# A change to a kernel

A Trainium2 kernel in raw Bass. Each change is traced through the code before it is run; then its result is given, and at the end why.

## The inputs

From the reference program:

~~~python
D_MODEL = 1024
BATCH = 1
SEQ = 1024
DEPTH = 1
RET_HEADS = 4
RET_DK = 128
RET_DV = 256
RET_CHUNK = 128
NSA_HEADS = 8
NSA_KV_GROUPS = 2
NSA_GROUP_HEADS = NSA_HEADS // NSA_KV_GROUPS
NSA_DK = 64
CMP_BLOCK = 32
CMP_STRIDE = 16
CMP_HIDDEN = 256
SEL_BLOCK = 64
SEL_TOPK = 8
WINDOW = 512
D_FF = 2816
CONV_W = 3
EPS = 1e-6
NEG = -1e30
FORCE = 1e9
IN_SIZES = (RET_HEADS * RET_DK, RET_HEADS * RET_DK, RET_HEADS * RET_DV, RET_HEADS * RET_DV,
            NSA_HEADS * NSA_DK,
            NSA_KV_GROUPS * NSA_DK, NSA_KV_GROUPS * NSA_DK, NSA_KV_GROUPS * NSA_DK,
            NSA_KV_GROUPS * NSA_DK, NSA_KV_GROUPS * NSA_DK, NSA_KV_GROUPS * NSA_DK,
            3 * NSA_HEADS, D_MODEL, D_MODEL)
N_IN = sum(IN_SIZES)
_first_inputs = first_inputs
_narrow_inputs = first_inputs
D_MIX = D_MODEL
D_RWKV = D_MIX // 2
D_S5 = D_MIX - D_RWKV
RWKV_HEAD = 64
N_RWKV_HEADS = D_RWKV // RWKV_HEAD
LORA_W = 64
LORA_A = 64
LORA_G = 128
S5_CH = 16
S5_STATE = 64
def setup_inputs(seed=0):
    out = dict(first_inputs(seed))
    for name, value in second_inputs(seed + 1).items():
        if name != "x":
            out[name + "_2"] = value
    return out
def setup_inputs(seed=0):
    import zlib
    import numpy as np
    out = dict(_drawn_inputs(seed))
    spreads = {}
    factors = {'cmp_b1_v': 3.581,
     'b_ada_2': 8.0,
     'rw_w2_2': 8.0,
     'rw_a0_2': 8.0,
     'rw_a2_2': 4.957,
     'rw_k_k_2': 23.07,
     'rw_k_a_2': 7.902,
     'rw_lnx_w_2': 32.166,
     'rw_lnx_b_2': 200.0,
     's5_a_re_2': 64.0,
     's5_a_im_2': 64.0,
     's5_log_dt_2': 64.0,
     's5_b_re_2': 64.0,
     's5_b_im_2': 64.0,
     's5_c_re_2': 64.0,
     's5_c_im_2': 64.0,
     's5_b_glu_2': 28.746,
     's5_gain_2': 24.631}
    for name, (base, spread) in spreads.items():
        noise = np.random.default_rng([zlib.crc32(name.encode()), seed]).standard_normal(out[name].shape)
        drawn = base * np.exp(spread * noise) if base else spread * noise
        out[name] = __import__('jax').numpy.asarray(drawn.astype(out[name].dtype))
    for name, factor in factors.items():
        out[name] = (out[name] * factor).astype(out[name].dtype)
    return out
~~~

## The kernel

This version passes the check below. Parts that the changes do not touch are left out, as marked.

~~~python
from contextlib import ExitStack, contextmanager
import numpy as np
import concourse.bass as bass
from concourse import mybir
P = 128
F32 = mybir.dt.float32
F32R = mybir.dt.float32r
ACT = mybir.ActivationFunctionType
ALU = mybir.AluOpType
AX = mybir.AxisListType.X
S = 1024
D = 1024
KD = D // P
NT = S // P
HALF = 512
NH = S // HALF
# ... lines 17 to 19 left out
KCR, VCR, KS, VS, KW, VW, GA, GB, GATE = 28, 29, 30, 31, 32, 33, 34, 42, 50
N_PROJ = 51
# ... lines 22 to 27 left out
N_BLK, SEL_K = 16, 8
N_KROWS = N_BLK + 2
WINDOW = 512
NEG = -1e30
FORCE = 1e9
N_PROJ2 = 18
ZR, ZK, ZV, ZLO, ZG, UU = 0, 4, 8, 12, 13, 14
S5_G, S5_P, S5_C = 32, 64, 16
GP = S5_G // 2
STEP = 8
NCK = S // STEP
KB = 1024
ARENA = 17 * KB
NORM_AT = 176
# ... lines 42 to 58 stand in the diff
    def do(self, ins):
        self.n += 1
        ins.then_inc(self.sem, 1)
# ... lines 62 to 67 left out
def both(names):
    return " ".join(f"{n}{b}" for n in names.split() for b in range(2)) + " "
def repeat(eng, n, body, between=None):
# ... lines 71 to 78 left out
def pairs(eng, n, body, between=None):
    def both_parities(p):
        for b in range(2):
            body(p, b)
# ... lines 83 to 94 stand in the diff
    ready_units = 0 if first is None else 1
# ... lines 96 to 102 stand in the diff
        @block.sync
# ... lines 104 to 139 left out
def three_pass(nc, acc, w_hi, w_lo, hi, lo, k_tiles, w_cols=slice(0, P), ready=None):
# ... lines 141 to 146 left out
def tile_products(nc, acc, w_hi, w_lo, hi, lo, k, k_tiles, w_cols=slice(0, P), halves=NH):
# ... lines 148 to 156 left out
PRM = {}
# ... lines 158 to 163 left out
ADA = 256
# ... lines 165 to 174 left out
        self.nc, self.env, self.ins = nc, env, ins
# ... lines 176 to 244 left out
                nc.vector.tensor_tensor(self.mid[i % 2][:, k, :], normed[g], gain, ALU.mult).then_inc(s["mid_done"], 1)
# ... lines 246 to 293 left out
RMS_SEMS = "squared0 squared1 summed total root_done diag_done root_turned row_done rstd_done norm_step hi_done lo_done first_low mid_done modulated "
def rms_programs(nc, mem, env, block, s, tot, name, at, tails, act_middle=None, ready_sums=None):
# ... lines 296 to 328 left out
        steps = Steps(dve, s["norm_step"])
# ... lines 330 to 349 left out
class SplitNorm:
    pool_unit = 1
    def __init__(self, nc, mem, env, name, gain=None, scale=None, shift=None, sums=None):
        self.nc, self.mem, self.env, self.name, self.gain, self.scale, self.shift = nc, mem, env, name, gain, scale, shift
        self.sums = sums
    def programs(self, block, s, tot, at, act_middle=None):
# ... lines 356 to 375 left out
                        nc.vector.tensor_tensor(mid[k % 2][:], xT[:, k, :], rstd, ALU.mult).then_inc(s["mid_done"], 1)
# ... lines 377 to 381 left out
    def first_low(self, dve):
        nc, hi, lo = self.nc, self.env["hi"], self.env["lo"]
        dve.wait_ge(self.s["hi_done"], 1)
        nc.vector.tensor_tensor(lo[:, 0, :], self.mid[0][:], hi[:, 0, :], ALU.subtract).then_inc(self.s["first_low"], 1)
        dve.wait_ge(self.s["first_low"], 1)
    def pool_part(self, pool):
        nc, hi, lo = self.nc, self.env["hi"], self.env["lo"]
        for k in range(1, KD):
            pool.wait_ge(self.s["hi_done"], k + 1)
            nc.gpsimd.tensor_tensor(lo[:, k, :], self.mid[k % 2][:], hi[:, k, :], ALU.subtract).then_inc(self.s["lo_done"], 1)
    def ready(self, pe, k):
        if k == 0:
            pe.wait_ge(self.s["first_low"], 1)
# ... lines 395 to 400 stand in the diff
        gain, scale, shift, name = self.gain, self.scale, self.shift, self.name
# ... lines 402 to 405 left out
        first, second = compact[:, 0:NT], compact[:, NT:2 * NT]
# ... lines 407 to 437 left out
                nc.vector.tensor_scalar(c, c, 1.0, None, ALU.add).then_inc(s["ada_ready"], 1)
            steps = Steps(dve, s["norm_step"])
# ... lines 440 to 456 left out
def norm_out(nc, mem, env, name, gain, out, sums):
# ... lines 458 to 460 left out
    rows = [mem.at(f"{name}_rows{i}", 128 + 4 * i, [P, D]) for i in range(NT)]
# ... lines 462 to 468 stand in the diff
            for i in range(NT):
                last = nc.tensor.matmul(tot[:, i:i + 1], sums[:, i * P:(i + 1) * P], ones[:, 0:1], start=True, stop=True)
            last.then_inc(s["total"], 1)
            pe.wait_ge(s["gains_ready"], KD)
# ... lines 473 to 482 left out
                nc.vector.tensor_scalar(diag[k][:], ident[:], prm[:, gain + k:gain + k + 1], None, ALU.mult).then_inc(s["gains_ready"], 1)
            steps = Steps(dve, s["norm_step"])
# ... lines 485 to 509 left out
def residual_gemm(nc, mem, env, name, weight, rhs, k_tiles, first, sums, xsave, gate=None, norm=None):
    xT, prm = env["xT"], env["prm"]
    sq = mem.at(f"{name}_sq", 202.5, [P, S])
    def epilogue(block, s, acc, ps):
# ... lines 514 to 524 left out
        def _(dve):
# ... lines 526 to 536 left out
            def add_square(u):
                dve.wait_ge(s["square_done"], u + 1)
                if u == 0:
                    nc.vector.tensor_copy(sums[:], sq[:]).then_inc(s["sum_done"], 1)
                else:
                    dve.wait_ge(s["sum_done"], u)
                    nc.vector.tensor_tensor(sums[:], sums[:], sq[:], ALU.add).then_inc(s["sum_done"], 1)
# ... lines 544 to 550 stand in the diff
    return lambda u: v[:, :, bass.ds(u * P, P)]
# ... lines 552 to 570 left out
def feed_forward(nc, mem, env, name, up, down, kind, norm, sums, spill, xsave, gate=None, w_ada=None):
# ... lines 572 to 612 left out
    names = ("raw_in0 raw_in1 x_saved total norm_step root_done diag_low diag_high rstd_done mid_done modulated b_high b_low_v b_low_p "
# ... lines 614 to 616 left out
             "vector_step conv_done activated g_made gt_step gt_made g_stored0 g_stored1 t_stored "
             "w_high w_low g_high g_low s_step s_made uses_done bank_done down_read x_back00 x_back01 x_back10 x_back11 "
             "square_done sum_done ")
# ... lines 620 to 626 stand in the diff
# ... lines 627 to 1059 left out
            steps = Steps(dve, s["vector_step"])
# ... lines 1061 to 1064 left out
                norm_steps = Steps(dve, s["norm_step"])
# ... lines 1066 to 1260 left out
                        nc.vector.tensor_copy(total, sq[i][0][:]).then_inc(s["sum_done"], 1)
# ... lines 1262 to 1332 left out
def projections_and_retention(nc, mem, env, w_in, projT, Y, s5d, N_, selT, ocmp, then, ins):
    prm, ident, hi, lo = env["prm"], env["ident"], env["hi"], env["lo"]
    N = len(PROJ_UNITS)
# ... lines 1336 to 1342 left out
    stage = [mem.at(f"proj_stage{b}", at + 24 + 4 * b, [P, NH, HALF]) for b in range(2)]
# ... lines 1344 to 1395 left out
    before = mem.at("cmp_before", 196, [P, N_BLK, N_BLK])
    keep = mem.at("cmp_keep", 197, [P, NT, N_BLK])
# ... lines 1398 to 1401 left out
    imp = mem.at("cmp_imp", 206.4375, [P, 4, NSA_G, N_BLK])
# ... lines 1403 to 1409 stand in the diff
              "v_stored1 wc_stored0 wc_stored1 k_done k_copied k_stored0 k_stored1 r8_done decay_spread decay_done turns_done tab_stored "
              "pos_in pos_turned pos_copied w1_in w2_in src_in shift_done pad_done hidden_done hid_act_done cmp_done cmp_copied "
              "gate_row_in gates_on gates_turned gates_copied tables_in pg_cleared q_in bias_in scores_done scores_taken exp_in exp_done "
# ... lines 1413 to 1419 stand in the diff
        score = ps["tot"][:, 1, 0:P]
# ... lines 1421 to 1435 left out
        def s5_matrices_gone(eng):
# ... lines 1437 to 1443 stand in the diff
                b = u % 2
                if u >= 2:
                    sp.wait_ge(s[f"weight_split{b}"], u // 2)
# ... lines 1447 to 1567 left out
            def split(u):
                b = u % 2
                pool.wait_ge(s[f"weight_loaded{b}"], 16 * (u // 2 + 1))
                if u >= 2:
                    pool.wait_ge(s[f"products_done{b}"], u // 2)
                pool_high(nc, w_hi[b][:], raw[b][:], mem.one).then_inc(s[f"weight_high{b}"], 1)
                pool.wait_ge(s[f"weight_high{b}"], u // 2 + 1)
                nc.gpsimd.tensor_tensor(w_lo[b][:], raw[b][:], w_hi[b][:], ALU.subtract).then_inc(s[f"weight_split{b}"], 1)
# ... lines 1576 to 1592 left out
        def _(pe):
# ... lines 1594 to 1767 left out
            for u in range(2, N):
# ... lines 1769 to 1785 left out
                last.then_inc(s[f"products_done{b}"], 1)
        @block.scalar
        def _(act):
            def store(u):
# ... lines 1790 to 1801 stand in the diff
# ... lines 1802 to 1808 left out
            def root(m):
                st = stats[m % 2]
# ... lines 1811 to 1886 left out
            for u in range(N):
# ... lines 1888 to 1918 left out
# ... lines 1919 to 1926 stand in the diff
# ... lines 1927 to 1931 left out
        def _(dve):
            steps = Steps(dve, s["vector_step"])
            def read_half(u):
# ... lines 1935 to 1941 stand in the diff
                else:
                    nc.vector.tensor_copy(stage[b][:, 1, :], acc[b][:, 1, :]).then_inc(s[f"acc_read{b}"], 1)
# ... lines 1944 to 1949 left out
            def gated(m):
# ... lines 1951 to 2293 left out
                nc.vector.tensor_tensor(lo[:, k, :], x(k), hi[:, k, :], ALU.subtract).then_inc(s["lo_done"], 1)
# ... lines 2295 to 2302 left out
def split_queries(nc, steps, one, qh, q_high, q_low):
    low, blk = slice(0, NSA_D), slice(NSA_D, NSA_D + N_KROWS)
    for half in (low, slice(NSA_D, P)):
        steps.link(nc.gpsimd.tensor_tensor(q_high[half], qh[low], one[low].broadcast_to([NSA_D, S]), ALU.mult))
# ... lines 2307 to 2313 stand in the diff
        self.N, self.projT, self.selT, self.ins = N, projT, selT, ins
        self.one = mem.one
        self.raw = [mem.at(f"nsa_kraw{j}", 168 + 8 * j, [P, NSA_G, S]) for j in range(2)]
    def programs(self, block, s, tot, at):
        super().programs(block, s, tot, at)
        nc, N, raw, projT, ins = self.nc, self.N, self.raw, self.projT, self.ins
# ... lines 2320 to 2322 left out
        def _(pool):
            for j, t in enumerate((KS, KW)):
                k = projT[t * P:(t + 1) * P, :].rearrange("(g d) t -> d g t", d=NSA_D)
                pool.dma_start(raw[j][low], k).then_inc(s["keys_in"], 16)
                pool.dma_start(raw[j][NSA_D:rows], ins[("k_krows", "k_wrows")[j]]).then_inc(s["keys_in"], 16)
# ... lines 2328 to 2334 stand in the diff
            for j, (both_parts, blk) in enumerate(((N["ks_both"], N["ks_blk"]), (N["kw_both"], N["kw_blk"]))):
                act.wait_ge(s["keys_in"], 64)
                nc.scalar.activation(both_parts[low], raw[j][low], ACT.Copy).then_inc(s["keys_high"], 1)
# ... lines 2338 to 2342 left out
                nc.vector.tensor_tensor(both_parts[NSA_D:P], raw[j][low], both_parts[low], ALU.subtract).then_inc(s["keys_rest"], 1)
    def pool_part(self, pool):
        N, s = self.N, self.s
        pool.wait_ge(s["query_in"], 48)
        pool.wait_ge(s["keys_rest"], 4)
        steps = Steps(pool, s["query_step"])
        split_queries(self.nc, steps, self.one, N["qh"], N["q_high"][0][0], N["q_low"][0][0]).then_inc(s["query_split"], 1)
        load_queries(self.nc, pool, N["q_raw"][0][1], self.projT, self.selT, self.ins, 1, s["second_in"])
    def second_queries(self, pool):
        N, s = self.N, self.s
        pool.wait_ge(s["query_split"], 1)
        pool.wait_ge(s["second_in"], 48)
# ... lines 2355 to 2360 stand in the diff
        ks_blk=mem.at("nsa_ks_blk", 144, [P, NSA_G, S], F32R),
# ... lines 2362 to 2374 left out
def nsa_attend(nc, mem, env, N, projT, selT, ocmp, then, ins):
# ... lines 2376 to 2384 left out
    banks = [(f"sc{b}", [P, S], F32) for b in range(2)] + [(f"{n}{b}", [P, HALF], F32) for n in ("pt", "ob") for b in range(2)]
    JOBS = [(p, b, i, r) for p in range(NP) for i in range(NT) for r in range(2) for b in range(2)]
    NJ, PER_PAIR = len(JOBS), 4 * NT
    first = lambda i, r: 0 if r == 0 else max(0, i - WINDOW // P)
    tiles = lambda i, r: i + 1 - first(i, r)
    GROUPS, before = [], []
    for j, (p, b, i, r) in enumerate(JOBS):
        before.append(len(GROUPS))
        for g in range(-(-tiles(i, r) // 4)):
# ... lines 2394 to 2405 stand in the diff
                        sp.wait_ge(s[f"q_split{b}"], p - 1)
                        sp.wait_ge(s[f"scores_done{b}"], PER_PAIR // 2 * (p - 1))
                    load_queries(nc, sp, q_raw[p % 2][b], projT, selT, ins, 2 * p + b, s[f"q_in{b}"])
# ... lines 2409 to 2412 left out
        def _(pool):
            steps = Steps(pool, s["pool_step"])
            def split(p, b):
                pool.wait_ge(s[f"q_in{b}"], 48 * p)
                if p > 1:
                    pool.wait_ge(s[f"scores_done{b}"], PER_PAIR // 2 * (p - 1))
                split_queries(nc, steps, mem.one, q_raw[p % 2][b], q_high[p % 2][b], q_low[p % 2][b]).then_inc(s[f"q_split{b}"], 1)
# ... lines 2420 to 2422 left out
            nc.gpsimd.tensor_tensor(w_lo, raw, w_hi, ALU.subtract).then_inc(s["weight_split"], 1)
# ... lines 2424 to 2455 left out
            def values(m):
                p, _, i, r = JOBS[2 * m]
                for n in groups_of(2 * m) + groups_of(2 * m + 1):
                    pe.wait_ge(s[f"group_copied{n % 2}"], n // 2 + 1)
                out = [ps[f"ob{i % 2}"][b * NSA_D:(b + 1) * NSA_D, 0:P] for b in range(2)]
                if r == 0:
                    if p == 0:
                        pe.wait_ge(s[f"o_in{i}"], 16)
                    pe.wait_ge(s[f"o_read{i % 2}"], p * (NT // 2) + i // 2)
                    for b in range(2):
                        h = 2 * p + b
                        nc.tensor.matmul(out[b], N["o"][:, i, h * NSA_D:(h + 1) * NSA_D], ident[:], start=True, stop=False)
                v = N["vs"] if r == 0 else N["vw"]
                cols = slice(p // 2 * NSA_D, (p // 2 + 1) * NSA_D)
                for t in range(tiles(i, r)):
                    end = t == tiles(i, r) - 1
                    for b in range(2):
                        last = nc.tensor.matmul(out[b], v[:, first(i, r) + t, cols], probT[(2 * m + b) % 4][:, t, :],
                                                start=False, stop=(r == 1 and end))
                        if end:
                            last.then_inc(s[f"o_done{b}"], 1)
# ... lines 2477 to 2486 left out
        def copy_group(eng, n, op):
# ... lines 2488 to 2491 left out
            dst = probT[j % 4][:, t0:t0 + nt, :].rearrange("p t c -> p (t c)")
            op(dst, ps[f"pt{n % 2}"][:, 0:nt * P]).then_inc(s[f"group_copied{n % 2}"], 1)
        @block.scalar
        def _(act):
            def exps(j):
# ... lines 2497 to 2502 left out
                nc.scalar.activation(prob[j % 4][:, 0:n], ps[f"sc{b}"][:, 0:n], ACT.Exp, bias=small[b][:, 0:1],
# ... lines 2504 to 2509 stand in the diff
                    for n in groups_of(j - 1):
                        copy_group(act, n, lambda o, x: nc.scalar.activation(o, x, ACT.Copy))
        @block.vector
        def _(dve):
# ... lines 2514 to 2518 left out
            steps = Steps(dve, s["vector_step"])
            def weight(j):
# ... lines 2521 to 2549 left out
def gated_epilogue(nc, mem, name, gate, store=None, other=None, split=None):
    gbuf = [mem.at(f"{name}_gate{b}", 192 + 4 * b, [P, S]) for b in range(2)]
    if store is None:
        mbuf = mem.at(f"{name}_other", 200, [P, S])
    st = [mem.at(f"{name}_stage{b}", (128 if store is not None else 92) + 4 * b, [P, S]) for b in range(2)]
    halves = lambda x: x.rearrange("p (h t) -> p h t", h=NH)
    def epilogue(block, s, acc, ps):
        @block.scalar
        def _(act):
            def body(p, b):
                u = 2 * p + b
                act.wait_ge(s[f"acc_read{b}"], p)
                act.dma_start(gbuf[b][:], gate[bass.ds(u * P, P), :]).then_inc(s[f"loaded{b}"], 16)
                act.wait_ge(s[f"loaded{b}"], 16 * p + 16)
# ... lines 2564 to 2583 stand in the diff
                    m_hi, m_lo = split
                    tile = lambda x: x[:, bass.ds(u, 1), :].rearrange("p k t -> p (k t)")
                    dve.wait_ge(s[f"acc_read{b}"], p + 1)
                    dve.wait_ge(s[f"stored{b}"], 16 * p + 16)
                    nc.vector.tensor_tensor(st[b][:], st[b][:], mbuf[:], ALU.add).then_inc(s["merged"], 1)
                    dve.wait_ge(s["merged"], u + 1)
                    nc.vector.tensor_scalar(tile(m_hi), st[b][:], 1.0, None, ALU.mult).then_inc(s[f"epilogue_b{b}"], 1)
                    dve.wait_ge(s[f"epilogue_b{b}"], p + 1)
                    nc.vector.tensor_tensor(tile(m_lo), st[b][:], tile(m_hi), ALU.subtract).then_inc(s["vector_step"], 1)
                    dve.wait_ge(s["vector_step"], u + 1)
            pairs(dve, KD, body)
    return epilogue
# ... lines 2596 to 2694 left out
def rwkv(nc, mem, env, zT, rw, ins, then, channel):
# ... lines 2696 to 2724 left out
# ... lines 2725 to 2735 stand in the diff
                eng.wait_ge(s[f"read_{b}"], at[(b, *key)])
        def written(eng, b, *key):
            eng.wait_ge(s[f"written_{b}"], at[(b, *key)] + 1)
# ... lines 2739 to 2741 left out
        def _(sp):
# ... lines 2743 to 2745 left out
            for f in range(T):
# ... lines 2747 to 2752 stand in the diff
                    sp.dma_start(dst[:], zT[(f + t) * P:(f + t + 1) * P, :]).then_inc(s["z_in"], 16)
# ... lines 2754 to 3062 left out
        def _(act):
# ... lines 3064 to 3071 left out
            def keys(f):
# ... lines 3073 to 3075 left out
            def mixed(f):
                for t in range(NH):
                    taken(act, f"W{t}", "rate", f)
# ... lines 3079 to 3085 stand in the diff
            def decay_before(f):
                act.wait_ge(s["excl_done"], f + 1)
# ... lines 3088 to 3201 left out
        def _(pool):
# ... lines 3203 to 3213 left out
            def chunk_decays(f):
                pool.wait_ge(s["e1_done"], f + 1)
                if f > 0:
                    taken(pool, "Q1", "gh", f - 1, 1)
# ... lines 3218 to 3223 stand in the diff
                pool.wait_ge(s["e1_done"], f + 1)
# ... lines 3225 to 3256 left out
            nc.gpsimd.tensor_tensor(w_lo[:], raw[:], w_hi[:], ALU.subtract).then_inc(s["weight_split"], 1)
# ... lines 3258 to 3260 left out
            st = Steps(dve, s["vector_step"])
# ... lines 3262 to 3265 left out
                nc.vector.tensor_tensor_scan(cs[:], chunk_mask[:], sig[:], 0.0, ALU.mult, ALU.add).then_inc(s["cs_done"], 1)
# ... lines 3267 to 3466 left out
def projections2_and_s5(nc, mem, env, w_in2, proj2T, uperm, yperm, xsave, gated, gate_rs, s5d, sums, rw, ins):
    prm, hi, lo, xT = env["prm"], env["hi"], env["lo"], env["xT"]
    units = list(range(UU, N_PROJ2)) + [ZLO, ZG] + list(range(ZLO))
    opened = {ZLO: rw["lora"], ZG: rw["glo"]}
    N, NU, NG = N_PROJ2 + 4, N_PROJ2 - UU, 4
# ... lines 3472 to 3476 left out
    zz = mem.at("glu_zz", 136, [P, NG, S])
# ... lines 3478 to 3489 left out
    stage = [mem.at(f"proj2_stage{b}", 128 + 4 * b, [P, S]) for b in range(2)]
# ... lines 3491 to 3503 left out
    norm = TwoNorms(nc, mem, env, "norm_mix2", gain=PRM["norm_final"], scale=ADA + 8, shift=ADA, sums=sums)
    group_slots = {}
# ... lines 3506 to 3524 stand in the diff
                b, t = u % 2, units[u]
                if u >= 2:
                    sp.wait_ge(s[f"weight_split{b}"], u // 2)
# ... lines 3528 to 3558 left out
            def split(u):
                b = u % 2
                pool.wait_ge(s[f"weight_loaded{b}"], 16 * (u // 2 + 1))
                if u >= 2:
                    pool.wait_ge(s[f"products_done{b}"], u // 2)
                n = tiles_of(u)
                pool_high(nc, w_hi[b][:, 0:n, :], raw[b][:, 0:n, :], mem.one).then_inc(s[f"weight_high{b}"], 1)
                pool.wait_ge(s[f"weight_high{b}"], u // 2 + 1)
                nc.gpsimd.tensor_tensor(w_lo[b][:, 0:n, :], raw[b][:, 0:n, :], w_hi[b][:, 0:n, :], ALU.subtract).then_inc(s[f"weight_split{b}"], 1)
# ... lines 3568 to 3576 left out
        def _(pe):
# ... lines 3578 to 3608 left out
            def gate_total():
                pe.wait_ge(s["gate_summed"], NG)
# ... lines 3611 to 3619 stand in the diff
                    last = nc.tensor.matmul(tot[:, h, c:c + P], env["ident"][0:NT, i:i + 1].broadcast_to([NT, P]), row[:], start=True, stop=True)
                last.then_inc(s["gate_spread"], 1)
# ... lines 3622 to 3629 left out
            for u in range(2, N):
# ... lines 3631 to 3636 left out
                for k in range(n):
# ... lines 3638 to 3645 stand in the diff
# ... lines 3646 to 3650 left out
        def _(act):
            rows = yperm.rearrange("(g o c) j m -> o j c g m", o=2, c=S5_C)
            def store(u):
# ... lines 3654 to 3660 stand in the diff
                else:
                    if u == NU:
                        act.wait_ge(s["rest_done"], 1)
                    dst = opened.get(t, stage[b])[:]
                    nc.scalar.activation(dst.rearrange("p (h t) -> p h t", h=NH), acc[b][:], ACT.Identity,
                                         scale=rest[:, t:t + 1]).then_inc(s[f"acc_half{b}"], 1)
# ... lines 3667 to 3673 stand in the diff
                nc.scalar.activation(x[rows, :], x[rows, :], kind).then_inc(s[f"opened{u % 2}"], 1)
# ... lines 3675 to 3683 left out
            def gate(u):
                b, p, g = u % 2, u // 2, u - GLU_SLOT
                act.wait_ge(s[f"products_done{b}"], p + 1)
                c = PRM["s5_b_glu_2"] + g
# ... lines 3688 to 3694 stand in the diff
                act.wait_ge(s[f"y_in{h}"], 16)
                nc.scalar.activation(zz[:, h, :].rearrange("p (m j) -> p m j", j=STEP), yin[h][:].rearrange("p j m -> p m j"),
# ... lines 3697 to 3699 left out
            for u in range(N):
# ... lines 3701 to 3711 left out
                if u == 5:
                    act.wait_ge(s["x_saved"], 16)
                    act.dma_start(vin[:], s5d["vin"]).then_inc(s["vin_in"], 16)
                if Y_SLOT <= u < Y_SLOT + 2:
                    for i in range(4):
# ... lines 3717 to 3734 stand in the diff
# ... lines 3735 to 3816 left out
# ... lines 3817 to 3823 stand in the diff
        self.zz = mem.at("mix2_gated", 136, [P, 4, S])
        self.rs = mem.at("mix2_rs", 152, [P, S])
    def load(self, sp, sem):
        sp.dma_start(self.zz[:], self.gated).then_inc(sem, 16)
        sp.dma_start(self.rs[:], self.gate_rs).then_inc(sem, 16)
    def programs(self, block, s, tot, at):
        nc, prm, hi, lo, zz, rs, xT = self.nc, self.env["prm"], self.env["hi"], self.env["lo"], self.zz, self.rs, self.env["xT"]
# ... lines 3831 to 3845 left out
                nc.vector.tensor_tensor(lo[:, 4 + k, :], zz[:, k, :], hi[:, 4 + k, :], ALU.subtract).then_inc(s["lo_done"], 1)
# ... lines 3847 to 3909 left out
def build(nc, ins, out):
    mem = Memory(nc)
# ... lines 3912 to 3919 left out
    mem.one = env["ones"][:, 0:1]
    mem.weights = [[mem.at(f"{n}{b}", at + 4 * b, [P, KD, P], F32 if n == "raw" else F32R) for b in range(2)]
                   for n, at in (("raw", 104), ("whi", 112), ("wlo", 120))]
    h = (env["hi"], env["lo"])
    scratch = lambda name, shape: nc.dram_tensor(name, shape, F32, kind="Internal").ap()
    projT = scratch("projT", [N_PROJ * P, S])
    proj2T = scratch("proj2T", [N_PROJ2 * P, S])
    yaT = scratch("yaT", [D, S])
# ... lines 3928 to 3934 left out
    gated = scratch("gated", [P, 4, S])
# ... lines 3936 to 3940 left out
    N = nsa_buffers(mem)
    projections_and_retention(nc, mem, env, w_in, projT, Y, s5d, N, selT, ocmp, columns(ins["w_ret_o"], KD)(0), ins)
# ... lines 3943 to 3953 stand in the diff
# ... lines 3954 to 3961 left out
    rwkv(nc, mem, env, proj2T, rw, ins, columns(ins["w_out_2"], KD)(0), channel)
    residual_gemm(nc, mem, env, "mix2_out", columns(ins["w_out_2"], KD), h, KD, 0, sums, xmid, gate=ADA + 16, norm=channel)
    up2 = [ins[n].rearrange("a (k p) n -> (a p) k n", p=P) for n in ("ffn_w_gate_2", "ffn_w_up_2")]
# ... lines 3965 to 3970 stand in the diff
    nc = _bacc.Bacc("TRN2", target_bir_lowering=False, num_devices=1)
    arrays = {name: np.ascontiguousarray(a) for name, a in inputs.items()}
    arrays.update(constants())
# ... lines 3974 to 3979 left out
~~~

## The check

Each version is built for the chip and then run in the instruction-level simulator with its race detector on. The run must end, and the outputs must be finite and agree with the reference within bounds. A version can fail by a data race, a semaphore race, a deadlock, NaN or inf, wrong values, a read of memory that it has not written, or a refusal by the build. The simulator fills memory that was never written with NaN and refuses most reads of bytes that still belong to an earlier tile.

## Change 1, to the kernel above

~~~diff
--- before.py
+++ after.py
@@ -42,17 +42,26 @@
 class Memory:
     def __init__(self, nc):
         self.nc = nc
+        self.retired, self.kept = [], {}
     def at(self, name, kib, shape, dtype=F32):
         return self.nc.alloc_sbuf_tensor_at(name, shape, dtype, offset=ARENA + int(kib * KB))
+SEMAPHORES = 157
 @contextmanager
-def phase(nc, names, banks=()):
+def phase(nc, mem, names, banks=(), keep=(), drop=()):
     with ExitStack() as ctx:
-        sems = {n: nc.alloc_semaphore(name=f"{n}_{nc.next_id()}") for n in names.split()}
+        names = names.split()
+        if len(names) + len(mem.retired) + len(mem.kept) > SEMAPHORES:
+            nc.clear_and_free_semaphores(mem.retired)
+            nc.all_engine_barrier()
+            mem.retired = []
+        sems = {n: nc.alloc_semaphore(name=f"{n}_{nc.next_id()}") for n in names}
         psum = {n: ctx.enter_context(nc.psum_tensor(f"{n}_{nc.next_id()}", shape, dt)) for n, shape, dt in banks}
+        if mem.retired:
+            nc.clear_and_free_semaphores(mem.retired)
         with nc.Block() as block:
             yield block, sems, psum
-        nc.clear_and_free_semaphores(list(sems.values()))
-        nc.all_engine_barrier()
+        mem.retired = [sem for n, sem in sems.items() if n not in keep] + [mem.kept.pop(n) for n in drop]
+        mem.kept.update({n: sems[n] for n in keep})
 class Steps:
     def __init__(self, eng, sem, base=0):
         self.eng, self.sem, self.base, self.n = eng, sem, base, 0
@@ -83,12 +92,11 @@
     repeat(eng, n // 2, both_parities, between)
     if n % 2:
         body(n // 2, 0)
-def gemm(nc, mem, name, n_units, k_tiles, weight, rhs, epilogue, extra="", norm=None, first=None, then=None, after=None):
+def gemm(nc, mem, name, n_units, k_tiles, weight, rhs, epilogue, extra="", norm=None, first=None, then=None, after=None, keep=(), drop=()):
     order = (1, 0) if first == 1 else (0, 1)
     raw, w_hi, w_lo = ([x[b] for b in order] for x in mem.weights)
     names = "weight_loaded0 weight_loaded1 hi_done0 hi_done1 split_done0 split_done1 products_done0 products_done1 "
-    names += "acc_read0 acc_read1 vector_step scalar_step stored0 stored1 loaded0 loaded1 epilogue_a0 epilogue_a1 epilogue_b0 epilogue_b1 " + extra
-    names += RMS_SEMS if norm else ""
+    names += "acc_read0 acc_read1 " + extra + (norm.SEMS if norm else "")
     banks = [(n, [P, NH, HALF], F32) for n in ("acc0", "acc1", "tot")[0:3 if norm else 2]]
     hi, lo = rhs
     last_unit = n_units + (1 if then is not None else 0)
@@ -96,7 +104,7 @@
     def nth(u):
         return u // 2 + 1 - (ready_units if u % 2 == 0 else 0)
     assert then is None or n_units % 2 == 0
-    with phase(nc, names, banks) as (block, s, ps):
+    with phase(nc, mem, names, banks, keep, drop) as (block, s, ps):
         acc = [ps["acc0"], ps["acc1"]]
         if norm:
             norm.programs(block, s, ps["tot"], NORM_AT)
@@ -395,6 +403,7 @@
         else:
             pe.wait_ge(self.s["lo_done"], k)
 class TwoNorms(SplitNorm):
+    SEMS = "total root_done diag_done rstd_done norm_step hi_done lo_done first_low mid_done modulated "
     def programs(self, block, s, tot, other, at):
         nc, prm, xT, hi = self.nc, self.env["prm"], self.env["xT"], self.env["hi"]
         ones, ident = self.env["ones"], self.env["ident"]
@@ -462,7 +471,7 @@
     o = out.rearrange("a (i p) d -> (a i) p d", p=P)
     TURNS = 3
     banks = [("tot", [P, HALF], F32)] + [(f"turn{b}", [P, KD, P], F32) for b in range(TURNS)]
-    with phase(nc, "gains_ready total norm_step root_done stored turned0 turned1 turned2 read0 read1 read2 ", banks) as (block, s, ps):
+    with phase(nc, mem, "gains_ready total norm_step root_done stored turned0 turned1 turned2 read0 read1 read2 ", banks) as (block, s, ps):
         tot = ps["tot"]
         @block.tensor
         def _(pe):
@@ -544,7 +553,7 @@
             for u in range(KD):
                 add(u)
                 add_square(u)
-    gemm(nc, mem, name, KD, k_tiles, weight, rhs, epilogue, extra="square_done sum_done x_kept " + (norm.SEMS if norm else ""), first=first,
+    gemm(nc, mem, name, KD, k_tiles, weight, rhs, epilogue, extra="square_done sum_done x_kept ", first=first,
          norm=norm)
 def columns(w, k_tiles):
     v = w.rearrange("a (k p) n -> (a p) k n", p=P)
@@ -620,7 +629,7 @@
     names += " ".join(f"row_in{i}" for i in range(ROW_SEMS)) + " " + " ".join(f"g_in{i}" for i in range(G_RING + 2)) + " "
     if w_ada is not None:
         names += "ada_scaled ada_in ada_step ada_done ada_summed ada_taken c_done "
-    with phase(nc, names, [(f"bk{i}", [P, NH, HALF], F32) for i in range(4)]) as (block, s, ps):
+    with phase(nc, mem, names, [(f"bk{i}", [P, NH, HALF], F32) for i in range(4)]) as (block, s, ps):
         bank = lambda i: ps[f"bk{i // 2}"][:, i % 2, :]
         tot = ps["bk3"]
         rstd = tot[:].rearrange("p h t -> p (h t)")
@@ -1403,7 +1412,7 @@
     vrow = [mem.at(f"nsa_vrow{j}", 191 + 4 * j, [P, S]) for j in range(2)]
     dre, dim, dt, x_, th, n_, rr, cosv, sinv, mag, pr, den, cre, cim, tA, tB, tC, ure, uim, r8 = range(20)
     ab_col = lambda i: ab[:, i, :]
-    names = both("weight_loaded weight_high weight_split products_done acc_half acc_read stored")
+    names = both("weight_loaded weight_high weight_split products_done acc_half acc_read unit_stored")
     names += ("consts chunk_loaded0 chunk_loaded1 chunk_loaded2 chunk_loaded3 gates_loaded silu_done turned kv_copied scores_masked "
               "q_scaled out_done state_done stats_done deviation_done normed y_gated vector_step scalar_step "
               "dt_in params_in b_in dt_row_done params_turned turned_in exp_dt ramp trig b_used wb_done wc_done v_turned v_copied v_stored0 "
@@ -1413,7 +1422,7 @@
               "p_done probs_turned probs_copied o_done o_taken o_stored sel_ready sel_turned sel_copied sel_stored "
               "vrow_in vrow_turned vrow_copied ") + START_SEMS
     banks = [("acc0", [P, NH, HALF], F32), ("acc1", [P, NH, HALF], F32), ("tot", [P, NH, HALF], F32), ("turn", [P, HALF], F32), ("s5", [P, HALF], F32)]
-    with phase(nc, names, banks) as (block, s, ps):
+    with phase(nc, mem, names, banks, keep=("unit_stored0", "unit_stored1")) as (block, s, ps):
         acc = [ps["acc0"], ps["acc1"]]
         turn = ps["turn"]
         outp = ps["tot"][:, 0, :]
@@ -1437,7 +1446,7 @@
             for b in range(2):
                 eng.wait_ge(s[f"wc_stored{b}"], 32)
         def unit_stored(eng, u):
-            eng.wait_ge(s[f"stored{u % 2}"], 16 * (u // 2 + 1))
+            eng.wait_ge(s[f"unit_stored{u % 2}"], 16 * (u // 2 + 1))
         @block.sync
         def _(sp):
             def load_weight(u):
@@ -1790,12 +1799,12 @@
                 b, p, t = u % 2, u // 2, PROJ_UNITS[u]
                 act.wait_ge(s[f"products_done{b}"], p + 1)
                 if u >= 2:
-                    act.wait_ge(s[f"stored{b}"], 16 * p)
+                    act.wait_ge(s[f"unit_stored{b}"], 16 * p)
                 by = dict(scale=NSA_D ** -0.5) if NQ <= t < KCR else {}
                 nc.scalar.activation(stage[b][:, 0, :], acc[b][:, 0, :], ACT.Copy, **by).then_inc(s[f"acc_half{b}"], 1)
                 act.wait_ge(s[f"acc_half{b}"], p + 1)
                 act.wait_ge(s[f"acc_read{b}"], p + 1)
-                act.dma_start(projT[t * P:(t + 1) * P, :], stage[b][:].rearrange("p h t -> p (h t)")).then_inc(s[f"stored{b}"], 16)
+                act.dma_start(projT[t * P:(t + 1) * P, :], stage[b][:].rearrange("p h t -> p (h t)")).then_inc(s[f"unit_stored{b}"], 16)
             def copies(m):
                 q = m % 2
                 if m == 0:
@@ -1919,8 +1928,6 @@
                 if 0 <= i < NT and third == 0:
                     tile_exp(i)
             store(N - 1)
-            unit_stored(act, N - 1)
-            unit_stored(act, N - 2)
             for b in range(2):
                 act.wait_ge(s[f"v_stored{b}"], 64)
                 act.wait_ge(s[f"k_stored{b}"], 64)
@@ -1935,7 +1942,7 @@
                 b, p = u % 2, u // 2
                 dve.wait_ge(s[f"products_done{b}"], p + 1)
                 if u >= 2:
-                    dve.wait_ge(s[f"stored{b}"], 16 * p)
+                    dve.wait_ge(s[f"unit_stored{b}"], 16 * p)
                 dve.wait_ge(s[f"acc_half{b}"], p + 1)
                 if NQ <= PROJ_UNITS[u] < KCR:
                     nc.vector.tensor_scalar(stage[b][:, 1, :], acc[b][:, 1, :], NSA_D ** -0.5, None, ALU.mult).then_inc(s[f"acc_read{b}"], 1)
@@ -2307,7 +2314,7 @@
     steps.link(nc.gpsimd.tensor_tensor(q_low[blk], qh[blk], one[blk].broadcast_to([N_KROWS, S]), ALU.mult))
     return nc.gpsimd.tensor_tensor(q_low[low], qh[low], q_high[low], ALU.subtract)
 class SplitTilesAndKeys(SplitTiles):
-    SEMS = "keys_in keys_high keys_rest edges_in query_in query_step query_split second_in second_step second_split "
+    SEMS = "hi_done lo_done keys_in keys_high keys_rest edges_in query_in query_step query_split second_in second_step second_split "
     pool_unit = 5
     def __init__(self, nc, mem, x, hi, lo, N, projT, selT, ins):
         super().__init__(nc, x, hi, lo)
@@ -2328,7 +2335,6 @@
             load_queries(nc, pool, N["qh"], projT, self.selT, ins, 0, s["query_in"])
             pool.dma_start(N["edges"][:], ins["k_edges"]).then_inc(s["edges_in"], 16)
             pool.dma_start(N["eye"][:], ins["k_ident"]).then_inc(s["edges_in"], 16)
-            pool.wait_ge(s["edges_in"], 32)
         @block.scalar
         def _(act):
             act.wait_ge(s["lo_done"], KD)
@@ -2355,6 +2361,7 @@
         steps = Steps(pool, s["second_step"])
         split_queries(self.nc, steps, self.one, N["q_raw"][0][1], N["q_high"][0][1], N["q_low"][0][1]).then_inc(s["second_split"], 1)
         pool.wait_ge(s["second_split"], 1)
+        pool.wait_ge(s["edges_in"], 32)
 def nsa_buffers(mem):
     return dict(
         ks_both=mem.at("nsa_ks_both", 136, [P, NSA_G, S], F32R),
@@ -2394,12 +2401,16 @@
             GROUPS.append((j, 4 * g, min(4, tiles(i, r) - 4 * g)))
     NG = len(GROUPS)
     before.append(NG)
-    with phase(nc, names, banks) as (block, s, ps):
+    left = [f"{n}_stored{b}" for n in ("unit", "ya") for b in range(2)]
+    with phase(nc, mem, names, banks, drop=left) as (block, s, ps):
         def groups_of(j, parity=None):
             return [n for n in range(before[j], before[j + 1]) if parity is None or n % 2 == parity]
         @block.sync
         def _(sp):
             sp.dma_start(raw, then).then_inc(s["weight_loaded"], 16)
+            for b in range(2):
+                sp.wait_ge(mem.kept[f"unit_stored{b}"], 16 * ((N_PROJ + 1 - b) // 2))
+                sp.wait_ge(mem.kept[f"ya_stored{b}"], 16 * (KD // 2))
             for p in range(1, NP):
                 for b in range(2):
                     if p > 1:
@@ -2504,6 +2515,9 @@
                                      accum_out=small[b][:, 1:2]).then_inc(s[f"exp_done{b}"], 1)
             exps(0)
             for j in range(NJ + 1):
+                if j == 1:
+                    for b in range(2):
+                        act.wait_ge(mem.kept[f"ya_stored{b}"], 16 * (KD // 2))
                 if j + 1 < NJ:
                     exps(j + 1)
                 if j > 0:
@@ -2564,20 +2578,21 @@
                 nc.scalar.activation(gbuf[b][:], gbuf[b][:], ACT.Sigmoid).then_inc(s[f"epilogue_a{b}"], 1)
                 if store is not None:
                     act.wait_ge(s[f"acc_read{b}"], p + 1)
-                    act.dma_start(store[bass.ds(u * P, P), :], st[b][:]).then_inc(s[f"stored{b}"], 16)
+                    act.dma_start(store[bass.ds(u * P, P), :], st[b][:]).then_inc(s[f"ya_stored{b}"], 16)
                 else:
                     act.wait_ge(s["merged"], u)
                     act.dma_start(mbuf[:], other[bass.ds(u * P, P), :]).then_inc(s[f"stored{b}"], 16)
             pairs(act, KD, body)
-            for b in range(2):
-                act.wait_ge(s[f"stored{b}"], 16 * (KD // 2))
+            if store is None:
+                for b in range(2):
+                    act.wait_ge(s[f"stored{b}"], 16 * (KD // 2))
         @block.vector
         def _(dve):
             def body(p, b):
                 u = 2 * p + b
                 dve.wait_ge(s[f"products_done{b}"], p + 1)
                 if store is not None:
-                    dve.wait_ge(s[f"stored{b}"], 16 * p)
+                    dve.wait_ge(s[f"ya_stored{b}"], 16 * p)
                 dve.wait_ge(s[f"epilogue_a{b}"], p + 1)
                 nc.vector.tensor_tensor(halves(st[b][:]), acc[b][:], halves(gbuf[b][:]), ALU.mult).then_inc(s[f"acc_read{b}"], 1)
                 if store is None:
@@ -2725,11 +2740,15 @@
     halves = [slice(t * HALF, (t + 1) * HALF) for t in range(NH)]
     raw, w_hi, w_lo = (x[0] for x in mem.weights)
     names = "weight_loaded weight_high weight_split channel_in " + " ".join(f"written_{b} read_{b}" for b in RWKV_BANKS) + (
-        " const_in z_in consts_done decay_done rate_done keys_raw keys_squared cs_done excl_done e1_done e2_done"
+        " const_in z_in consts_done keys_raw keys_squared cs_done excl_done e1_done e2_done"
         " excl_exp mix_done bonus_rhs keys_inv keys_root keys_used keys_done r_done bb_done kb_done ab_done qt_done eyew_done"
         " st_done y_squared y_inv y_root y_affine y_bonus y_last gate_weighed high low vector_step pool_step")
     banks = [(n, [P, 2, HALF], F32) for n in "XWPQ"]
-    with phase(nc, names, banks) as (block, s, ps):
+    left = ("unit_stored1", "rs_stored")
+    N_UNITS = N_PROJ2 + 4
+    def unit_stored(eng):
+        eng.wait_ge(mem.kept["unit_stored1"], 16 * (N_UNITS // 2))
+    with phase(nc, mem, names, banks, drop=left) as (block, s, ps):
         X, W, PB, QB = (ps[n] for n in "XWPQ")
         def free(eng, b, *key):
             if at[(b, *key)] > 0:
@@ -2747,6 +2766,9 @@
                 if f > 0:
                     for b in ("Q0", "Q1"):
                         written(sp, b, "m", f - 1, 3)
+                if f == 1:
+                    unit_stored(sp)
+                    sp.wait_ge(mem.kept["rs_stored"], 16)
                 if f > 1:
                     taken(sp, "X1", "rn", f - 2, 1)
                 for dst, t in ((R[f % 2], ZR), (k, ZK), (v, ZV)):
@@ -3079,7 +3101,9 @@
                 nc.scalar.activation(mix[:], a[:], ACT.Identity, bias=one_less[:, f:f + 1], scale=col("rw_k_a_2", f)).then_inc(s["mix_done"], 1)
             def decays(f):
                 act.wait_ge(s["cs_done"], f + 1)
-                if f > 0:
+                if f == 0:
+                    unit_stored(act)
+                else:
                     act.wait_ge(s["eyew_done"], f)
                 nc.scalar.activation(e1[:], cs[:], ACT.Exp, scale=-DECAY).then_inc(s["e1_done"], 1)
                 nc.scalar.activation(e2[:], cs[:], ACT.Exp, scale=DECAY).then_inc(s["e2_done"], 1)
@@ -3218,6 +3242,8 @@
                 nc.gpsimd.tensor_tensor(eyew[:], eye2[:].unsqueeze(1).broadcast_to([P, 16, L]), ends(), ALU.mult).then_inc(s["eyew_done"], 1)
             def decay_before(f):
                 pool.wait_ge(s["cs_done"], f + 1)
+                if f == 0:
+                    unit_stored(pool)
                 nc.gpsimd.tensor_tensor(excl[:], cs[:], sig[:], ALU.subtract).then_inc(s["excl_done"], 1)
             def scaled(f):
                 pool.wait_ge(s["bonus_rhs"], f + 1)
@@ -3506,19 +3532,19 @@
     for i in range(8):
         group_slots[(Z_SLOT + i // 4, 1 + 2 * (i % 4))] = ("z", i)
         group_slots[(Y_SLOT + i // 4, 1 + 2 * (i % 4))] = ("y", i)
-    names = both("weight_loaded weight_high weight_split products_done acc_half acc_read stored") + RMS_SEMS
-    names += ("ada_ready x_done rest_done x_saved turns_in vin_in decay_in u_in wc_in z_done v_read v_done scanned states_done toep_zero banded y_done "
+    names = both("weight_loaded weight_high weight_split products_done acc_half acc_read unit_stored") + TwoNorms.SEMS
+    names += ("ada_ready x_done rest_done x_saved turns_in vin_in decay_in u_in wc_in z_done v_read scanned states_done toep_zero banded y_done "
               "y_copied y_stored0 y_stored1 y_stored2 y_stored3 vector_step y_in0 y_in1 y_in2 y_in3 gelu_done z_high z_split gate_summed "
               "gate_total gate_inverse gate_root gate_turned gate_row gate_spread rs_copied rs_stored opened0 opened1 rw_consts ")
     banks = [("acc0", [P, NH, HALF], F32), ("acc1", [P, NH, HALF], F32), ("tot", [P, NH, HALF], F32), ("zy", [P, NH, HALF], F32)]
-    with phase(nc, names, banks) as (block, s, ps):
+    with phase(nc, mem, names, banks, keep=("unit_stored1", "rs_stored")) as (block, s, ps):
         acc = [ps["acc0"], ps["acc1"]]
         zy = [ps[n][:, h, :].rearrange("p (q m) -> p q m", q=4) for n in ("zy", "tot") for h in range(NH)]
         norm.programs(block, s, ps["tot"], ps["zy"], NORM_AT)
         permuted = lambda b, h: stage[b][:].rearrange("p (j h m) -> p h m j", h=NH, j=STEP)[:, h]
         in_chunks = lambda b, h: acc[b][:, h, :].rearrange("p (m j) -> p m j", j=STEP)
         def unit_stored(eng, u):
-            eng.wait_ge(s[f"stored{u % 2}"], 16 * (u // 2 + 1))
+            eng.wait_ge(s[f"unit_stored{u % 2}"], 16 * (u // 2 + 1))
         @block.sync
         def _(sp):
             for u in range(N):
@@ -3611,9 +3637,10 @@
                 for i in range(NT):
                     last = nc.tensor.matmul(tot[:, 0, i:i + 1], gsums[:, i * P:(i + 1) * P], env["ones"][:, 0:1], start=True, stop=True)
                 last.then_inc(s["gate_total"], 1)
-            def gate_spread():
+            def gate_turn():
                 pe.wait_ge(s["gate_root"], 1)
                 nc.tensor.transpose(tot[0:NT, 1, 0:P], compact[:], env["ident"][:]).then_inc(s["gate_turned"], 1)
+            def gate_spread():
                 pe.wait_ge(s["gate_row"], 1)
                 for i in range(NT):
                     h, c = divmod(i * P, HALF)
@@ -3638,8 +3665,10 @@
                     last = tile_products(nc, acc[b], w_hi[b], w_lo[b], x_hi, x_lo, k, n)
                     if k == n - 1:
                         last.then_inc(s[f"products_done{b}"], 1)
-                    if u == N - 1 and k == 5:
+                    if u == N - 1 and k == 4:
                         gate_total()
+                    if u == N - 1 and k == n - 2:
+                        gate_turn()
                     if u == N - 1 and k == n - 1:
                         gate_spread()
                     kind, i = group_slots.get((u, k), (None, None))
@@ -3654,7 +3683,7 @@
                 b, p, t = u % 2, u // 2, units[u]
                 act.wait_ge(s[f"products_done{b}"], p + 1)
                 if u >= 2:
-                    act.wait_ge(s[f"stored{b}"], 16 * p)
+                    act.wait_ge(s[f"unit_stored{b}"], 16 * p)
                 if u < NU:
                     nc.scalar.activation(permuted(b, 0), in_chunks(b, 0), ACT.Copy).then_inc(s[f"acc_half{b}"], 1)
                     dst = uperm.rearrange("r j m -> r (j m)")[u * P:(u + 1) * P, :]
@@ -3667,7 +3696,7 @@
                     dst = proj2T[t * P:(t + 1) * P, :]
                 act.wait_ge(s[f"acc_half{b}"], p + 1)
                 act.wait_ge(s[f"acc_read{b}"], p + 1)
-                act.dma_start(dst, opened.get(t, stage[b])[:]).then_inc(s[f"stored{b}"], 16)
+                act.dma_start(dst, opened.get(t, stage[b])[:]).then_inc(s[f"unit_stored{b}"], 16)
             def open_low_rank(u):
                 unit_stored(act, u)
                 x, rows, kind = (rw["lora"], slice(0, 64), ACT.Tanh) if units[u] == ZLO else (rw["glo"], slice(0, P), ACT.Sigmoid)
@@ -3688,7 +3717,7 @@
                 nc.scalar.activation(gout[b][:].rearrange("p (h t) -> p h t", h=NH), acc[b][:], ACT.Sigmoid, bias=prm[:, c:c + 1])\
                     .then_inc(s[f"acc_half{b}"], 1)
                 act.wait_ge(s[f"acc_read{b}"], p + 1)
-                act.dma_start(gated[:, g], zz[:, g, :]).then_inc(s[f"stored{b}"], 16)
+                act.dma_start(gated[:, g], zz[:, g, :]).then_inc(s[f"unit_stored{b}"], 16)
             def channel(h):
                 if h == 0:
                     act.wait_ge(s["y_done"], 8)
@@ -3717,18 +3746,13 @@
                         outputs(4 * (u - Y_SLOT) + i)
             act.wait_ge(s["gate_inverse"], 2)
             nc.scalar.activation(compact[:], compact[:], ACT.Sqrt).then_inc(s["gate_root"], 1)
-            store(N - 1)
             act.wait_ge(s["gate_turned"], 1)
             nc.scalar.activation(row[:], ps["tot"][0:NT, 1, 0:P], ACT.Copy).then_inc(s["gate_row"], 1)
+            store(N - 1)
             act.wait_ge(s["gate_spread"], 1)
             nc.scalar.activation(rs[:], ps["tot"][:].rearrange("p h t -> p (h t)"), ACT.Copy).then_inc(s["rs_copied"], 1)
             act.wait_ge(s["rs_copied"], 1)
             act.dma_start(gate_rs, rs[:]).then_inc(s["rs_stored"], 16)
-            act.wait_ge(s["rs_stored"], 16)
-            unit_stored(act, N - 2)
-            unit_stored(act, N - 1)
-            for i in range(4):
-                act.wait_ge(s[f"y_stored{i}"], 16 * STEP * 2)
         @block.vector
         def _(dve):
             steps = Steps(dve, s["vector_step"])
@@ -3817,7 +3841,7 @@
             nc.vector.reciprocal(compact[:], compact[:]).then_inc(s["gate_inverse"], 1)
             read(N - 1)
 class GatedTiles:
-    SEMS = "x_back0 x_back1 gated_scaled "
+    SEMS = "hi_done lo_done x_back0 x_back1 gated_scaled "
     pool_unit = 1
     def __init__(self, nc, mem, env, gated, gate_rs, xsave):
         self.nc, self.env, self.gated, self.gate_rs, self.xsave = nc, env, gated, gate_rs, xsave
@@ -3943,11 +3967,11 @@
     keys = SplitTilesAndKeys(nc, mem, lambda k: Y[k // 2][:, k % 2, :], env["hi"], env["lo"], N, projT, selT, ins)
     gemm(nc, mem, "ret_out", KD, KD, columns(ins["w_ret_o"], KD), h,
          gated_epilogue(nc, mem, "ret_out", projT[GA * P:(GA + KD) * P, :], store=yaT), norm=keys, first=1,
-         extra=SplitTilesAndKeys.SEMS, after=keys.second_queries)
+         extra="ya_stored0 ya_stored1 loaded0 loaded1 epilogue_a0 epilogue_a1 ", after=keys.second_queries, keep=("ya_stored0", "ya_stored1"))
     nsa_attend(nc, mem, env, N, projT, selT, ocmp, columns(ins["w_nsa_o"], 4)(0), ins)
     merged = (mem.at("merged_hi", 128, [P, KD, S], F32R), mem.at("merged_lo", 160, [P, KD, S], F32R))
     gemm(nc, mem, "nsa_out", KD, 4, columns(ins["w_nsa_o"], 4), h,
-         gated_epilogue(nc, mem, "nsa_out", projT[GB * P:(GB + KD) * P, :], other=yaT, split=merged), extra="merged ", first=0, then=columns(ins["w_out"], KD)(0))
+         gated_epilogue(nc, mem, "nsa_out", projT[GB * P:(GB + KD) * P, :], other=yaT, split=merged), extra="stored0 stored1 loaded0 loaded1 epilogue_a0 epilogue_a1 epilogue_b0 epilogue_b1 vector_step merged ", first=0, then=columns(ins["w_out"], KD)(0))
     sums, sums_g = (mem.at(f"square_sums{i}", (36, 202.5)[i], [P, S]) for i in range(2))
     residual_gemm(nc, mem, env, "mix_out", columns(ins["w_out"], KD), merged, KD, 0, sums, xmid)
     up = ins["w_up"].rearrange("a (k p) n -> (a p) k n", p=P)
@@ -3965,6 +3989,8 @@
     feed_forward(nc, mem, env, "ffn2", lambda i, f: up2[i][:, :, f * P:f * P + P], rows(ins["ffn_w_down_2"]), "silu",
                  (None, ADA + 32, ADA + 24), [(None, sums)], spill, xmid, gate=ADA + 40)
     norm_out(nc, mem, env, "final", PRM["final_gain_2"], out, sums)
+    nc.clear_and_free_semaphores(mem.retired)
+    nc.all_engine_barrier()
 def kernel(**inputs):
     import concourse.bacc as _bacc
     from concourse.bass_utils import run_bass_kernel_spmd as _run
~~~

### Trace

1. Hunks in order.
- `Memory`/`phase`: adds `retired` and `kept`; the clear moves to the start of the next phase and the trailing barrier goes.
- `gemm`: trims its names, takes SEMS from `norm.SEMS`, adds keep/drop.
- `TwoNorms.SEMS` is new; `norm_out`, `residual_gemm` and `feed_forward` change only their calls or names.
- `projections_and_retention`: `stored` becomes `unit_stored`, both kept, with the two tail waits removed.
- `SplitTilesAndKeys`: SEMS gains hi/lo; the `edges_in` wait moves to `second_queries`.
- `nsa_attend`: drops four kept semaphores and gains waits on SP and ACT.
- `gated_epilogue`: `ya_stored`, with tail waits only when `store is None`.
- `rwkv`: drops `unit_stored1` and `rs_stored`, waits on SP, ACT and Pool; names `decay_done`, `rate_done` go.
- `projections2_and_s5`: renames, `v_done` goes, `gate_total` moves to k 4, `gate_turn` splits off at n-2, `row` copy precedes `store(N - 1)`, tail waits go.
- `GatedTiles.SEMS`, `build`: extras, and a final clear with a barrier.

2. Can a deferred clear hit a semaphore in use? New semaphores are allocated while retired ones are still owned, so the sets are disjoint. With no overflow, the clear precedes `with nc.Block()` and touches only retired names. Their ids are free for the following phase, whose instructions come after this Block's end. The old code cleared directly after the Block, so it already rested on the Block's end ordering the engines; that ordering is unchanged. On overflow, clear and `all_engine_barrier()` precede allocation, and `retired = []` prevents a second clear. Closed, apart from outstanding DMA increments.

3. Life of kept names. Projections keeps `unit_stored0/1`; `ret_out` adds `ya_stored0/1`; `nsa_attend` waits on all four inside its Block and pops them afterwards. The clear comes in `nsa_out`. `projections2` then keeps `unit_stored1`, `rs_stored`; `rwkv` pops them after its Block. No key collides, and none is read after its pop.

4. Counts in `nsa_attend`. N_PROJ is 51: parity 0 has 26 stores, `(51+1)//2 = 26`; parity 1 has 25, `51//2 = 25`. `ya_stored{b}` gets 4 increments of 16, and the wait is 16 * 4 = 64. All are full totals, so by the Trainium skill's DMA page the data has landed and no increment remains.

5. What can be outstanding when `ret_out` starts? `store(u)` waits `unit_stored{b} >= 16 * p` before reusing the stage. At u=50, p=25, units up to 48 of parity 0 have landed; at u=49, p=24, those up to 47. Only 49 and 50 remain. `ret_out` reads GA, KS, KW and query rows of projT. `PROJ_UNITS` is left out; GB rows at its end are first read by `nsa_out`, after step 4's waits. The stage address `at + 24` is also omitted, so overlap with `ret_out` buffers cannot be judged.

6. `ya_stored` and its stage. The store reads `st` at 128..136 KiB. In `ret_out` DVE waits `ya_stored{b} >= 16 * p`: 0, 16, 32, 48; the last store of each parity is outstanding at the end. In `nsa_attend` ACT runs `exps(0)`, then `exps(1)` at j=0, then waits 64 for both at j=1, before `exps(2)` and the first `copy_group`. Thus a buffer there that is first filled by `copy_group`, or `prob[2]`, is protected. The loop has ACT copying every group of `j - 1`. `prob[0]` and `prob[1]` have unseen addresses. The yaT read in `nsa_out` is ordered by that same wait and the Block end.

7. `edges_in`. Two loads give 32. The wait is now Pool's last line in `second_queries`, passed as `after`, still in the same phase. `edges` and `eye` belong to the attention phase, so nothing printed reads them earlier. Closed.

8. Trimmed names. `ret_out` has `store` set: it uses loaded, epilogue_a, ya_stored, acc_read; all given. `nsa_out` uses `merged`, `stored`, `epilogue_b`, `vector_step`; all in its extra. Its `norm` is None. Visible `SplitTilesAndKeys` uses hi/lo, keys and query names, all present. `GatedTiles` has lo_done. Whether hidden lines use `v_done`, `rate_done` or other trimmed RMS names is not shown.

9. Does the gate tail deadlock? N=22, n=8 for unit 21. PE at k=4 waits `gate_summed` 4 and emits `gate_total`. DVE makes `gate_inverse` 2, printed before `read(N - 1)`. ACT waits it, takes the root, and waits `gate_turned` before `store(N - 1)`. PE at k=6 waits `gate_root`, transposes, does k=7 and raises `products_done1`, then waits `gate_row`. ACT raises `gate_row` straight after the transpose, then stores. Nobody in this chain needs unit 21's product before it exists. No cycle.

10. PSUM there. `gate_total` writes `tot[:, 0, 0:8]`; `gate_turn` writes `tot[0:8, 1, 0:P]`, the other bank. DVE's read of the first precedes `gate_inverse`; ACT's read of the second precedes `gate_row`, before `gate_spread` overwrites both banks. acc banks are distinct, so products between them lose no written bits. Moving `gate_total` one k earlier keeps its wait; old y groups are done before gates can be summed.

11. `y_stored` tail waits removed. The outputs go to yperm and are read back as `y_in{h}`, on which ACT waits before `channel`. The loads that would wait on `y_stored` are in omitted lines. A round trip that was already correct needs the stores landed before the load, so full counts are plausibly observed there, but the line is not printed.

12. `unit_stored0` in `projections2`. It is not kept. Unit 20, parity 0, p=10, raises it to 176; the removed `unit_stored(act, N - 2)` was one wait for that. Would the next clear meet an outstanding increment, and would the t=10 load at f=2 be unordered if that store is ordinary? `rwkv` waits only for `unit_stored1`. ACT's printed tail has no other wait for it. SP, PE, Pool and especially DVE lines 3735 to 3816 are left out, and a scratch reuse of `stage[0]` there would need a wait on `unit_stored0`. The asymmetric keep set does not prove its presence. This stays open: neither closing line nor failure is printed.

13. Parity 1 and rs. `N_UNITS // 2` is 11, so 176 is the total for units 1..21. `rwkv` SP loads tiles 0, 4, 8 at f=0 and waits before tiles 1, 5, 9 at f=1. Assuming the final pair carries t=10 and t=11, these first matter at f=2 and f=3, later than the wait. ACT waits before `e1`, Pool before `excl`, guarding writes over the old stage. `rs_stored` 16 is awaited at f=1, ahead of the gate_rs reload for the channel provided that reload is not issued earlier. Both totals close before the drop.

14. Final clear. `norm_out` leaves its names in `mem.retired`; `build` clears them and ends with a barrier. `mem.kept` is empty.

15. Weighing. No printed line produces a certain failure: counts, lifetimes and the new PE/ACT order hold. The riskiest changed access is unit 20's unkept store, whose possible failure would be a semaphore race at the clear or a DRAM race; its deciding lines are missing. For the visible new accesses, the riskiest is the late `ya_stored` read of `st`, closed by ACT's wait at j=1. The forecast leans to passing.

Verdict before the run: it passes the check (chance of passing: 70 in 100).

### Result

The version failed with a semaphore race.

~~~text
SemaphoreRace: Pool (I-23377) clears semaphore 237:unit_stored0_21209 from 176 to 0 but is not ordered after these increments of it, which may then land after it:
  Activation (I-23049) (incremented it to 176)
~~~

## Trying a fix

Step 12 found this: Activation's increment to 176 is unit 20's store (p=10) on `unit_stored0`, unkept, so Pool clears it before `rwkv` after the removed `unit_stored(act, N - 2)`. A full-count wait is needed.

~~~diff
--- before.py
+++ after.py
@@ -3754,4 +3754,5 @@
             act.wait_ge(s["rs_copied"], 1)
             act.dma_start(gate_rs, rs[:]).then_inc(s["rs_stored"], 16)
+            unit_stored(act, N - 2)
         @block.vector
         def _(dve):
~~~

For u=20 the wait asks for 16 * 11 = 176, the full count, so the last increment precedes the Block end and Pool's clear. It follows all of ACT's work and cannot block its own store. The deferred waits on `unit_stored1` and `rs_stored` stay. The risk is a hidden second race: `y_stored` is likely awaited by the unprinted `y_in` loads, and unseen `rwkv` buffers may overlap `rs`. Passing is the likelier outcome. Chance of passing: 84 in 100.

The patched version passed the check.

The run confirms that ACT's restored wait for the full count lets the version pass; it was not run on a chip. The patch cures the fault and puts back one deleted line. It gives up the deferral of that wait: ACT again stays in the Block until unit 20's store has landed. Keeping `unit_stored0` and waiting for 176 in `rwkv` is another place, not tried. That `stage[0]` is reused there was a guess at left-out lines, as was the reading of `y_stored`.

## Why change 1 failed

The deciding rule is the message's: a clear must be ordered after every earlier increment of its semaphore, which may otherwise land after it. The Trainium skill's DMA page supports it, since only the full count shows completion; the Block's end shows that ACT issued the DMA, not that it finished. Before the change, ACT's own tail wait stood ahead of that end. On a chip the race is real: a late increment would leave a freed semaphore nonzero, and that page wants it 0 at first DMA use.

The trace in hindsight. Step 12 reached the place but ended "This stays open", and step 15 leaned to a pass. Step 12 supposed that a "scratch reuse of `stage[0]`" might supply a wait that nothing printed showed.

The tail hunk shows what became of the removed waits. Those on `rs_stored` and `unit_stored(act, N - 1)` reappear in `rwkv` on kept semaphores; `unit_stored(act, N - 2)` reappears nowhere in print, and its semaphore is not kept. The printed waits on `unit_stored0` in `store(u)` stop at 16 * 8 = 128. That made a semaphore race the likeliest failure, and the forecast should have leaned to it.

Step 2 closed the deferred clear "apart from outstanding DMA increments", which was the very condition to carry to every phase with a trimmed tail. Step 11's question about `y_stored` brought no failure: the patched version does not restore those waits and passes, so a full wait elsewhere likely orders them. The counts in steps 4, 5 and 13 recount correctly.

To carry over. When a change removes end-of-phase DMA waits and keeps some semaphores for a later phase, list each semaphore's final total and find a wait for that total before its clear. A reuse wait of the form `16 * p` always leaves the last DMA uncovered.
